# A change to a kernel

A Trainium2 kernel in raw Bass for eight cores. Each change is traced through the code before it is run; then its result is given, and at the end why.

## The inputs

From the reference program:

~~~python
D_MODEL = 1024
BATCH = 1
SEQ = 512
DEPTH = 1
DEC_BATCH = 1
DEC_SEQ = 32
PAST_LEN = 1024
CHUNK = 64
EPS = 1e-6
H_A = 8
Q_LORA = 384
KV_LORA = 256
NOPE = 64
ROPE = 32
V_A = 64
ROPE_THETA = 10000.0
Q_BLOCK = 128
MLA_SCALE = (NOPE + ROPE) ** -0.5
H_B = 8
DH_B = 64
BAND_PREV = 8
BAND = (BAND_PREV + 1) * CHUNK
WINDOW_B = BAND_PREV * CHUNK
REL_CLIP = 256
BAND_SCALE = DH_B ** -0.5
PEER_HEADS = 8
N_KEYS = 128
N_EXPERTS = N_KEYS * N_KEYS
D_KEY = 256
TOPK = 16
PEER_BLOCK = 128
PLE_DIM = 256
IN_SPLITS = (Q_LORA, KV_LORA, ROPE, H_B * DH_B, H_B * DH_B, H_B * DH_B, D_MODEL, D_MODEL)
IN_COLS = sum(IN_SPLITS)
kernel_name = "hybrid_mla_band_peer_stream_step"
_drawn_inputs = setup_inputs
def setup_inputs(seed: int = 0) -> dict:
    key = jax.random.key(seed)
    ks = iter(jax.random.split(key, 40))
    nrm = lambda shape, s=1.0: jax.random.normal(next(ks), shape, jnp.float32) * s
    gain = lambda shape: 1.0 + nrm(shape, 0.05)
    wb = min(WINDOW_B, PAST_LEN)
    return {
        "x_prompt": nrm((BATCH, SEQ, D_MODEL)),
        "x_sample": nrm((DEC_BATCH, DEC_SEQ, D_MODEL)),
        "cache_latent": nrm((DEPTH, DEC_BATCH, PAST_LEN, KV_LORA)),
        "cache_krope": nrm((DEPTH, DEC_BATCH, PAST_LEN, ROPE)),
        "cache_band_k": nrm((DEPTH, DEC_BATCH, wb, H_B, DH_B)),
        "cache_band_v": nrm((DEPTH, DEC_BATCH, wb, H_B, DH_B)),
        "p_prompt": nrm((DEPTH, BATCH, SEQ, PLE_DIM)),
        "p_sample": nrm((DEPTH, DEC_BATCH, DEC_SEQ, PLE_DIM)),
        "g_mix": gain((DEPTH, D_MODEL)),
        "w_in": nrm((DEPTH, D_MODEL, IN_COLS), D_MODEL ** -0.5),
        "g_q_lora": gain((DEPTH, Q_LORA)),
        "g_kv_lora": gain((DEPTH, KV_LORA)),
        "w_uq": nrm((DEPTH, Q_LORA, H_A * (NOPE + ROPE)), Q_LORA ** -0.5),
        "w_uk": nrm((DEPTH, KV_LORA, H_A, NOPE), KV_LORA ** -0.5),
        "w_uv": nrm((DEPTH, KV_LORA, H_A, V_A), KV_LORA ** -0.5),
        "rel_bias": nrm((DEPTH, H_B, 2 * REL_CLIP + 1), 0.1),
        "w_a_proj": nrm((DEPTH, H_A * V_A, D_MODEL), (H_A * V_A) ** -0.5),
        "w_b_proj": nrm((DEPTH, H_B * DH_B, D_MODEL), (H_B * DH_B) ** -0.5),
        "w_out": nrm((DEPTH, D_MODEL, D_MODEL), D_MODEL ** -0.5),
        "g_ffn": gain((DEPTH, D_MODEL)),
        "w_query": nrm((DEPTH, D_MODEL, PEER_HEADS * D_KEY), D_MODEL ** -0.5),
        "sub_keys": nrm((DEPTH, PEER_HEADS, 2, N_KEYS, D_KEY // 2), (D_KEY // 2) ** -0.5),
        "expert_u": nrm((DEPTH, N_EXPERTS, D_MODEL), D_MODEL ** -0.5),
        "expert_v": nrm((DEPTH, N_EXPERTS, D_MODEL), 0.5),
        "g_ple": gain((DEPTH, D_MODEL)),
        "w_ple_gate": nrm((DEPTH, D_MODEL, D_MODEL), D_MODEL ** -0.5),
        "w_ple_proj": nrm((DEPTH, PLE_DIM, D_MODEL), PLE_DIM ** -0.5),
        "g_final": gain((D_MODEL,)),
    }
def setup_inputs(seed=0):
    import zlib
    import numpy as np
    out = dict(_drawn_inputs(seed))
    spreads = {}
    factors = {'g_q_lora': 4.268, 'rel_bias': 3.13, 'g_ple': 6.317}
    for name, (base, spread) in spreads.items():
        noise = np.random.default_rng([zlib.crc32(name.encode()), seed]).standard_normal(out[name].shape)
        drawn = base * np.exp(spread * noise) if base else spread * noise
        out[name] = __import__('jax').numpy.asarray(drawn.astype(out[name].dtype))
    for name, factor in factors.items():
        out[name] = (out[name] * factor).astype(out[name].dtype)
    return out
~~~

## The kernel

This version passes the check below. Parts that the changes do not touch are left out, as marked.

~~~python
from contextlib import ExitStack
import numpy as np
import concourse.bass as bass
from concourse import mybir
F32 = mybir.dt.float32
F32R = mybir.dt.float32r
U32 = mybir.dt.uint32
ALU = mybir.AluOpType
ACT = mybir.ActivationFunctionType
AXX = mybir.AxisListType.X
AXXY = mybir.AxisListType.XY
CORES = 8
P = 128
D = 1024
KD = D // P
SEQ, SAMP, PAST = 512, 32, 1024
T = SEQ + SAMP
H2 = T // 2
CH = SEQ // CORES
OS = SAMP // CORES
R = CH + OS
OWN = SEQ - CH
QL, KVL, NOPE, ROPE = 384, 256, 64, 32
HEADS, PAIRS = 8, 4
# ... lines 25 to 30 left out
WIN = 512
# ... lines 32 to 38 left out
TT = 5
# ... lines 40 to 47 left out
PANELS = [("latent", 1), ("bk", 3), ("cq", 2), ("gate0", 4), ("up", 0), ("gate1", 1), ("bq", 2), ("gate2", 4), ("gate3", 1),
          ("bv", 0), ("mla_cache", 2), ("uv_bias", 4), ("band_cache", 3), ("a_proj", 1), ("b_proj", 0), ("out0", 2),
# ... lines 50 to 52 left out
USED = {"latent": [("lat_out", 5), ("squared", KD)], "cq": [("cq_out", 1)], "gate0": [("gate_out", 1)], "up": [("qlat_out", 4)],
        "gate1": [("gate_out", 2)], "bq": [("bq_out", 1)], "gate2": [("gate_out", 3)], "gate3": [("gate_out", 4)],
        "bk": [("bandK_out", 2 * PAIRS)], "bv": [("bandV_out", TT)], "mla_cache": [("sample_mixed", 1)],
# ... lines 56 to 59 left out
HALF = D // 2
GATE_PARTS = (slice(0, 352), slice(352, HALF))
# ... lines 62 to 71 left out
def schedule():
# ... lines 73 to 88 left out
    steps = both("query", 0) + [("rows", 0)] + both("score", 0) + both("repeat", 0) + [("norm", 0)]
# ... lines 90 to 95 left out
def rows_of(t):
    return P if t < TT - 1 else SAMP
# ... lines 98 to 100 left out
        last = nc.tensor.matmul(out, lhs, rhs, start=j == 0, stop=j == n - 1)
    return last
def layer(nc, d):
    with ExitStack() as outer:
        named = {}
        def S(name):
            if name not in named:
                named[name] = outer.enter_context(nc.semaphore(name))
            return named[name]
        def sb(c, name, shape, dtype=F32):
            return c.enter_context(nc.sbuf_tensor(name, shape, dtype))
        ps = outer.enter_context(nc.psum_tensor("banks", [P, 8, 512], F32))
# ... lines 113 to 121 left out
        with ExitStack() as c:
            h_low = sb(c, "h_low", [P, KD, T], F32R)
            with ExitStack() as first:
                rot = sb(first, "rot", [P, TT, 2 * ROPE])
                rope_k = sb(first, "rope_k", [P, TT, 2 * ROPE])
# ... lines 127 to 143 left out
            bandV = sb(c, "bandV", [P, TT, HEADS * 64])
            lat = sb(c, "lat", [P, TT, LATU])
            rcol = sb(c, "rcol", [P, 8])
# ... lines 147 to 150 left out
            kr4 = sb(c, "kr4", [P, TT, P])
# ... lines 152 to 181 left out
            h_high = sb(c, "h_high", [P, KD, T], F32R)
            w_high = sb(c, "w_high", [P, KD, 512], F32R)
        with ExitStack() as c:
            ple1 = sb(c, "ple1", [P, KD, HALF])
# ... lines 186 to 211 left out
            g_fin = sb(c, "g_fin", [R, D])
            g_fin2 = sb(c, "g_fin_halves", [P, HALF])
            y_sample = sb(c, "y_sample", [P, D])
            x = sb(c, "x_sample", [R, D])
            x2 = sb(c, "x_halves", [P, HALF])
            pT = sb(c, "pT", [P, 2, R])
# ... lines 218 to 223 stand in the diff
            spent = qT[:, :, :, :].rearrange("p j s r -> p (j s r)")
            value2 = hfT[:, :, :].rearrange("p c t -> p (c t)")[:, 0:HALF]
            hpT, gate2 = spent[:, 0:HALF].rearrange("p (c t) -> p c t", c=KD), spent[:, HALF:2 * HALF]
            square2, y2 = buf[:, 0, 0:HALF], gate2
            gate_sample = repS
        def slot_in(name):
# ... lines 230 to 237 left out
        mcT, mc = panel("mla_cache", NC, PAST), panel("mla_cache", PAST // P, KVL, 2048)
        uv = panel("uv_bias", NC, 512)
        bias = panel("uv_bias", PAIRS, SEQ, 1024)
        bcK, bcV = panel("band_cache", PAIRS, WIN), panel("band_cache", 4, 512, 2048)
        ple_gate = [panel("ple0", KD, HALF), ple1]
        steps = schedule()
# ... lines 244 to 249 stand in the diff
            return x_in[c // 2][:, c % 2, :]
        def squared(c):
            return square[:, c if c < 2 else 1 + (c - 1) % 3, :]
        B_AT = [(b, slice(j * R, (j + 1) * R)) for b, n in ((2, 4), (3, 2), (4, 2)) for j in range(n)]
        OUT_AT = [(b, slice(j * R, (j + 1) * R)) for b, n in ((6, 4), (7, 2), (0, 1), (1, 1)) for j in range(n)]
        def columns(bank, n, width=R):
            return ps[:, bank, 0:n * width].rearrange("p (m t) -> p m t", m=n)
        def halves(i):
            return slice(i * H2, (i + 1) * H2)
# ... lines 259 to 264 left out
        with nc.Block("layer") as block:
            @block.sync
            def _(sp):
                def load(tile, name, sem):
                    sp.dma_start(tile, d[name]).then_inc(S(sem), 16)
                def load_panel(name):
                    before = [n for n, s in PANELS if s == SLOT_OF[name]]
                    if name != before[0]:
                        for sem, value in USED[before[before.index(name) - 1]]:
                            sp.wait_ge(S(sem), value)
                    width = 3072 if name == "uv_bias" else d[name].shape[1]
                    sp.dma_start(ring[:, SLOT_OF[name], 0:width], d[name][:, 0:width]).then_inc(slot_in(name)[0], 16)
                def load_half(name, n):
                    cut = slice(SLOT // 2 * n, SLOT // 2 * (n + 1))
                    sem, value = HALVES[name][n]
                    sp.wait_ge(S(sem), value)
                    sp.dma_start(ring[:, SLOT_OF[name], cut], d[name][:, cut]).then_inc(slot_in(name)[0], 16)
                load(gain[:, :], "gains", "gain_in")
                latent_rows = d["latent"].rearrange("p (c n) -> p c n", c=KD)
                for i in range(4):
                    sp.dma_start(x_in[i], d["xT"][:, 2 * i:2 * i + 2, :]).then_inc(S(f"x_in{i}"), 16)
                    cut = slice(2 * i, 2 * i + 2)
                    sp.dma_start(latw[:, cut, :], latent_rows[:, cut, 0:LATU]).then_inc(S(f"x_in{i}"), 16)
                half = W_CUT * 512
                sp.dma_start(ring[:, SLOT_OF["bk"], 0:half], d["bk"][:, 0:half]).then_inc(S("bk_first_in"), 16)
                load(const[:, :], "consts", "const_in")
                sp.dma_start(ring[:, SLOT_OF["bk"], half:2 * half], d["bk"][:, half:2 * half]).then_inc(slot_in("bk")[0], 16)
                for name in ("cq", "gate0"):
                    load_panel(name)
                load(rope_k[:, :, :], "rope_k", "rope_in")
                load(rope_q[:, :], "rope_q", "rope_in")
                load(gkv[:, :], "gkv", "rope_in")
                sp.wait_ge(S("squared"), KD)
                sp.wait_ge(S("high_ready"), KD)
                sp.wait_ge(S("tail_ready"), KD)
                sp.wait_ge(S("low_ready"), KD)
                for name in ("up", "gate1", "bq"):
                    load_panel(name)
                load(krS[:, 0:PAST], "cache_krT", "tables_in")
                load(mask[:, :], "mask", "tables_in")
                sp.dma_start(xT[:, :, :], d["xT"][:, :, OWN:OWN + R]).then_inc(S("tables_in"), 16)
                for name in ("gate2", "gate3", "bv"):
                    load_panel(name)
                sp.wait_ge(S("pool_step"), 9)
                for a in range(4):
                    first = 3072 + BANDR * a
                    sp.dma_start(biasS[SR * a:SR * (a + 1), 0:BANDR], d["uv_bias"][0:SR, first:first + BANDR]).then_inc(S("bias_in"), 16)
                sp.dma_start(biasS[0:SR, BANDR:BANDR + SAMP], d["uv_bias"][0:SR, 3072 + WIN:3072 + BANDK]).then_inc(S("bias_in"), 16)
                sp.wait_ge(S("latent_ready"), TT)
                sp.dma_start(d["o_latent"][0:CH, :], lat[CH:P, 3, 0:KVL]).then_inc(S("own_out"), 16)
                sp.dma_start(d["o_latent"][CH:R, :], lat[0:OS, 4, 0:KVL]).then_inc(S("own_out"), 16)
                sp.wait_ge(S("krope_ready"), 1)
                sp.dma_start(d["o_krope"][0:CH, :], kr4[CH:P, 3, 0:ROPE]).then_inc(S("own_out"), 16)
                sp.dma_start(d["o_krope"][CH:R, :], kr4[0:OS, 4, 0:ROPE]).then_inc(S("own_out"), 16)
                sp.dma_start(d["o_kept"], d["band_kept"]).then_inc(S("results_out"), 16)
                for name in ("mla_cache", "uv_bias", "band_cache", "a_proj"):
                    load_panel(name)
# ... lines 322 to 337 stand in the diff
                load_panel("query1")
                load(g_fin[:, :], "g_fin", "last_in")
                load(pT[:, :, :], "pT", "last_in")
                load(g_fin2[:, :], "g_fin2", "last_in")
                for name in ("query2", "query3", "ple0"):
                    load_panel(name)
                sp.wait_ge(S("sample_y_ready"), 1)
                sp.dma_start(d["o_y"][sr, :], y_sample[sr, :]).then_inc(S("results_out"), 16)
                sp.wait_ge(S("y_ready"), 1)
                for n in range(2):
                    sp.dma_start(d["o_y"][0:CH, HALF * n:HALF * (n + 1)], y2[CH * n:CH * (n + 1), :]).then_inc(S("results_out"), 16)
                sp.wait_ge(S("results_out"), 64)
            @block.gpsimd
            def _(pool):
# ... lines 352 to 364 left out
                for c in range(KD):
                    pool.wait_ge(S(f"x_in{c // 2}"), 32)
                    nc.gpsimd.tensor_scalar(h_tail[:, c, :], x_of(c)[:, OWN:T], gain[:, G_MIX + c:G_MIX + c + 1], None, ALU.mult
                                            ).then_inc(S("tail_ready"), 1)
                for n, name in ((2, "bk"), (4, "bv")):
                    pool.wait_ge(S("high_ready"), KD + n)
                    if name == "bv":
                        pool.wait_ge(S("bandV_out"), 1)
                    nc.gpsimd.tensor_tensor(low(name)[:, POOL_CUT:KD, :], panel(name, KD, 512)[:, POOL_CUT:KD, :],
                                            w_high[:, POOL_CUT:KD, :].bitcast(F32), ALU.subtract).then_inc(S("tail_ready"), 1)
                pool.wait_ge(S("tables_in"), 16 * 3)
                pool.wait_ge(S("bandV_out"), TT)
# ... lines 377 to 405 left out
            def _(pe):
# ... lines 407 to 413 left out
                for c in range(KD):
                    pe.wait_ge(S("lat_high_ready" if c > 1 else "lat_first_ready"), max(1, c // 2))
                    pe.wait_ge(S("high_ready"), c + 1)
                    for t in range(TT - 1):
                        nc.tensor.matmul(ps[:, 2 + t, 0:LATU], h_high[:, c, t * P:(t + 1) * P], lat_high[:, c, :],
                                         start=c == 0, stop=False)
                    pe.wait_ge(S("low_ready"), c + 1)
                    for t in range(TT - 1):
                        nc.tensor.matmul(ps[:, 2 + t, 0:LATU], h_low[:, c, t * P:(t + 1) * P], lat_high[:, c, :],
                                         start=False, stop=False)
                    pe.wait_ge(S("lat_low_ready"), c // 2 + 1)
                    for t in range(TT - 1):
                        last = nc.tensor.matmul(ps[:, 2 + t, 0:LATU], h_high[:, c, t * P:(t + 1) * P], lat_low[:, c, :],
# ... lines 427 to 429 left out
                pe.wait_ge(S("tail_ready"), KD)
# ... lines 431 to 437 left out
                for j, first, (t0, m) in [(i, 0, (i * P, P)) for i in range(TT - 1)] + [(TT - 1, 32 * a, (SEQ, SAMP)) for a in range(4)]:
# ... lines 439 to 444 left out
                def two_tiles(bank, at, w, col, rows, start, stop):
                    for n in range(2):
                        last = nc.tensor.matmul(ps[64 * n:64 * n + 64, bank, at], w[:, col + 64 * n:col + 64 * n + 64], rows,
                                                start=start, stop=stop)
                    return last
                def column_out(bank, w, rows, m, first=0):
                    for c in range(rows.shape[1]):
                        last = two_tiles(bank, slice(m * R, (m + 1) * R), w[:, c, :], first + m * P, rows[:, c, :],
                                         c == 0, c == rows.shape[1] - 1)
                    return last
                def columns_out(bank, w, rows, n, first=0):
                    for m in range(n):
                        last = column_out(bank, w, rows, m, first)
                    return last
                def band_keys(i, n):
                    b, half = i // 2, i % 2
                    out, f, t = ps[:, 1 - half, 0:H2], slice(b * P, (b + 1) * P), halves(half)
                    if n == 0:
                        if i == 0:
                            pe.wait_ge(S("high_ready"), KD + 2)
                        if i == 1:
                            pe.wait_ge(S("rooted"), 2)
                        if i >= 2:
                            pe.wait_ge(S("bandK_in"), i - 1)
                        for c in range(KD):
                            nc.tensor.matmul(out, w_high[:, c, f], h_high[:, c, t], start=c == 0, stop=False)
                    if n == 1:
                        for c in range(KD):
                            nc.tensor.matmul(out, w_high[:, c, f], h_low[:, c, t], start=False, stop=False)
                    if n == 2:
                        for c in range(KD):
                            if i == 0 and c in (0, W_CUT):
                                pe.wait_ge(S("low_ready"), KD + (1 if c == 0 else 2))
                            if i == 0 and c == POOL_CUT:
                                pe.wait_ge(S("tail_ready"), KD + 1)
                            last = nc.tensor.matmul(out, low("bk")[:, c, f], h_high[:, c, t], start=False, stop=c == KD - 1)
                        last.then_inc(S("bandK_out"), 1)
                def keys_beside(i, bank, w, rows, n, between=None):
                    for m in range(n):
# ... lines 484 to 487 left out
                        if m == 0:
                            yield
                        last = column_out(bank, w, rows, m)
                    yield last
                def gate_beside(i, gate, bank, between=None):
                    by = keys_beside(i, bank, panel(f"gate{gate}", KD, 512), hn, 4, between)
# ... lines 494 to 516 stand in the diff
                    w = panel("bv", KD, 512)
                    for c in range(KD):
                        for a in range(4):
                            last = nc.tensor.matmul(ps[32 * a:32 * a + SAMP, 1, 0:P], h_tail[:, c, SEQ - OWN:T - OWN],
                                                    w[:, c, a * P:(a + 1) * P], start=c == 0, stop=c == KD - 1)
                    last.then_inc(S("bandV_out"), 1)
                for n in range(3):
# ... lines 524 to 534 left out
                pe.wait_ge(S("lat_in"), TT)
# ... lines 536 to 552 left out
                for f in range(NC):
                    for j in range(PAIRS):
                        for hh in range(2):
                            r = slice(64 * hh, 64 * hh + 64)
# ... lines 557 to 565 left out
                pe.wait_ge(S("latent_ready"), TT)
# ... lines 567 to 603 left out
                def turn_prob(j, bank):
                    for b in range(4):
                        last = turned(ps[:, bank, b * P:(b + 1) * P], prob[:, j, b * P:(b + 1) * P], P)
                    last.then_inc(S("prob_turned"), 1)
# ... lines 608 to 625 left out
                for j in range(PAIRS):
                    two = slice(2 * j, 2 * j + 2)
                    for f in range(NC):
                        nc.tensor.matmul(ps[:, MLA_BANK[j], :], qlP[:, f, two, :].rearrange("p h t -> p (h t)"), cT[:, f, :],
                                         start=f == 0, stop=False)
                for j in range(PAIRS):
                    r = slice(ROPE * j, ROPE * (j + 1))
# ... lines 633 to 639 stand in the diff
                for n in range(2):
                    for a in range(4):
                        nc.tensor.matmul(ps[32 * a:32 * a + SR, 3, 0:KVL], probTS[0][:, 2 * a + n, :], mc[:, 2 * a + n, :],
# ... lines 643 to 649 stand in the diff
                for p in range(PAIRS):
                    for a in range(4):
                        nc.tensor.matmul(ps[32 * a:32 * a + SR, 7, 0:BANDR], qbS[:, SR * p:SR * (p + 1)],
# ... lines 653 to 678 stand in the diff
                    if j == 2:
                        pe.wait_ge(S("sample_weighed"), 2)
                    if j == 3:
                        pe.wait_ge(S("oS_in"), 1)
                    for hh in range(2):
                        r = slice(64 * hh, 64 * hh + 64)
                        last = nc.tensor.matmul(ps[r, j, :], qbT[r, j, :], bandK[r, j, 0:SEQ], start=True, stop=True)
# ... lines 686 to 689 left out
                pe.wait_ge(S("probT_even_in"), 2)
                pe.wait_ge(S("probT_odd_in"), 2)
# ... lines 692 to 696 left out
                for j in range(2):
                    pe.wait_ge(S("band_ready"), j + 1)
                    pe.wait_ge(S("biased"), 4 + j)
                    turn_prob(j, 2 + j)
# ... lines 701 to 703 left out
                for hd in range(HEADS):
                    r = slice(64 * (hd % 2), 64 * (hd % 2) + 64)
# ... lines 706 to 708 left out
                for j in range(2, PAIRS):
                    pe.wait_ge(S("band_ready"), j + 1)
                    pe.wait_ge(S(("probT_even_in", "probT_odd_in")[j % 2]), 3)
                    turn_prob(j, 2 + j % 2)
                pe.wait_ge(S("oS_in"), 2)
                pe.wait_ge(S("probT_even_in"), 4)
                pe.wait_ge(S("probT_odd_in"), 4)
                for hd in range(HEADS):
                    r = slice(64 * (hd % 2), 64 * (hd % 2) + 64)
                    last = accumulate(nc, ps[r, 7, (hd // 2) * CH:(hd // 2 + 1) * CH],
                                      [(bandV[:, b, hd * 64:(hd + 1) * 64], probT[:, b, hd * CH:(hd + 1) * CH]) for b in range(4)])
# ... lines 720 to 750 left out
                def rows_in(sample):
                    if not sample:
                        pe.wait_ge(S("x_ready"), 4)
                    for c in range(KD // 2):
                        for n in range(2):
                            if sample:
                                out, rows = ps[sr, 4 + n, c * P:(c + 1) * P], xT[:, 4 * n + c, CH:R]
                            else:
                                out, rows = ps[64 * n:64 * n + 64, 0, c * P:(c + 1) * P], xT[:, 4 * n + c, 0:CH]
                            nc.tensor.matmul(out, rows, const[:, C_IDENT:C_IDENT + P], start=c == 0, stop=False)
# ... lines 761 to 782 left out
                def query_of(j):
# ... lines 784 to 787 left out
                    for m in range(4):
                        for c in range(KD):
                            if j == 0 and m == 0:
                                pe.wait_ge(S("hfT_in"), c + 1)
                            last = two_tiles(2 + j % 2, slice(m * R, (m + 1) * R), w[:, c, :], m * P, hfT[:, c, :],
                                             c == 0, c == KD - 1)
                    last.then_inc(S("query_out"), 1)
                def scores(u):
                    if u == 0:
                        pe.wait_ge(S("ffn_in"), 16)
                    if u >= 2:
                        pe.wait_ge(S("score_in"), u - 1)
                    if u != SAMPLE_UNIT:
                        j = pair_of(u)
                        pe.wait_ge(S("qT_in"), j + 1)
                        for hh in range(2):
                            r = slice(64 * hh, 64 * hh + 64)
                            for s in range(2):
                                last = nc.tensor.matmul(ps[r, 6 + u % 2, s * NK:(s + 1) * NK],
                                                        qT[:, j, s, r], keys[:, 2 * (2 * j + hh) + s, :],
                                                        start=True, stop=True)
                    else:
                        pe.wait_ge(S("qTS_in"), PAIRS)
                        for s in range(2):
                            last = accumulate(nc, ps[0:SR, 6 + u % 2, s * NK:(s + 1) * NK],
                                              [(qTS[:, s, SR * hd:SR * (hd + 1)], keys[:, 2 * hd + s, :]) for hd in range(HEADS)])
                    last.then_inc(S("route_scored"), 1)
                def value():
                    pe.wait_ge(S("last_in"), 16 * 5)
                    pe.wait_ge(S("ffn_rooted"), 1)
                    for c in range(2):
                        for n in range(2):
                            last = nc.tensor.matmul(ps[64 * n:64 * n + 64, 1, :], pT[:, c, 0:CH], ple_proj[:, c, HALF * n:HALF * (n + 1)],
                                                    start=c == 0, stop=c == 1)
                    last.then_inc(S("ple_value_out"), 1)
                def sample_step(j):
                    if j == 1:
# ... lines 825 to 831 left out
                        for c in range(2):
                            for a in range(4):
                                last = nc.tensor.matmul(ps[32 * a:32 * a + OS, 1, 0:2 * P], pT[:, c, sr],
                                                        ple_proj[:, c, 2 * P * a:2 * P * (a + 1)], start=c == 0, stop=c == 1)
# ... lines 836 to 848 left out
                for step in steps:
# ... lines 850 to 853 left out
                    elif step[0] == "rows":
# ... lines 855 to 882 left out
                    if len(items) - SPLIT - KEEP_UP < i <= len(items) - SPLIT:
                        for n in range(2):
                            nc.tensor.matmul(ps[:, 5, :], const[:, C_IDENT:C_IDENT + P], ple_proj[:, n, 0:HALF], start=True, stop=True)
# ... lines 886 to 908 left out
            def _(act):
                def copy(out, src, sem, scale=1.0):
                    nc.scalar.activation(out, src, ACT.Copy, scale=scale).then_inc(S(sem), 1)
# ... lines 912 to 927 left out
                for i in range(4):
                    act.wait_ge(S(f"x_in{i}"), 32)
                    for c in (2 * i, 2 * i + 1):
                        nc.scalar.activation(h_high[:, c, :], x_of(c), ACT.Copy, scale=gain[:, G_MIX + c:G_MIX + c + 1]
                                             ).then_inc(S("high_ready"), 1)
# ... lines 933 to 939 left out
                for cut in (slice(0, W_CUT), slice(W_CUT, KD)):
                    act.wait_ge(*((S("bk_first_in"), 16) if cut.start == 0 else slot_in("bk")))
                    nc.scalar.activation(w_high[:, cut, :], panel("bk", KD, 512)[:, cut, :], ACT.Copy).then_inc(S("high_ready"), 1)
# ... lines 943 to 945 left out
                root(rcol[:, 0:TT], ps[:, 7, 300:300 + TT], D, "rooted")
                act.wait_ge(S("pool_step"), 1)
                act.wait_ge(S("inverted"), 1)
                for t in range(TT):
                    act.wait_ge(S("lat_out"), t + 1)
                    n = rows_of(t)
                    if t < TT - 1:
                        copy(lat[:, t, :], ps[:, 2 + t, 0:LATU], "lat_in", rcol[:, t:t + 1])
                    else:
                        for a in range(4):
                            r = slice(32 * a, 32 * a + SAMP)
                            part = nc.scalar.activation(lat[0:SAMP, t, LATQ * a:LATQ * (a + 1)], ps[r, 2 + t, 0:LATQ], ACT.Copy,
                                                        scale=rcol[r, t:t + 1])
# ... lines 959 to 968 left out
                copy(rope_t[:, :, :], columns(6, 2), "rope_turned")
# ... lines 970 to 975 left out
                copy(qnT[:, :, :], columns(3, PAIRS), "qnT_in")
                sigmoid(1, 5)
                for i in (0, 2):
                    act.wait_ge(S("qlat_out"), i + 1)
                    for tile, cols, sem in ((qlP, slice(0, CH), "qlP_in"), (qlS, slice(CH, R), "qlS_in")):
                        copy(tile[:, i // 2].rearrange("p (a h) t -> p h a t", h=2)[:, i % 2],
                             columns((6, 7, 2, 3)[i], 4)[:, :, cols], sem)
                act.wait_ge(S("bq_out"), 1)
                copy(qbT[:, :, :], columns(4, PAIRS)[:, :, 0:CH], "qbT_in", BAND_SCALE)
                for f in range(NC):
                    act.wait_ge(S("c_turned"), f + 1)
                    copy(cT[:, f, :], ps[:, 5 + f, :], "cT_in")
                act.wait_ge(S("c_turned"), 4)
                copy(krT[:, :], ps[:, 2, :], "cT_in")
                sigmoid(2, 3)
                act.wait_ge(*slot_in("bv"))
                act.wait_ge(S("bandK_out"), 2 * PAIRS)
                for cut in (slice(0, W_CUT), slice(W_CUT, KD)):
# ... lines 994 to 1002 stand in the diff
                for a in range(4):
                    copy(bandV[0:SAMP, TT - 1, a * P:(a + 1) * P], quarter[32 * a:32 * a + SAMP, :], "bandV_in")
                act.wait_ge(S("sample_peaked"), 1)
                nc.scalar.activation(probS[:, :], ps[:, 3, 0:MLAR + SAMP], ACT.Exp, bias=merge[:, 0, 1:2], scale=MLA_SCALE,
                                     accum_out=merge[:, 0, 2:3]).then_inc(S("mla_exp"), 1)
                for j in range(PAIRS):
                    act.wait_ge(S("mla_peaked"), j + 1)
                    nc.scalar.activation(prob[:, j, :], prob[:, j, :], ACT.Exp, bias=small[:, 24 + j:25 + j], scale=MLA_SCALE,
                                         accum_out=small[:, 32 + j:33 + j]).then_inc(S("mla_exp"), 1)
# ... lines 1012 to 1026 stand in the diff
                even_in(0)
                even_in(2)
                def band_softmax(j):
                    act.wait_ge(S("band_peaked"), j + 1)
                    nc.scalar.activation(prob[:, j, :], prob[:, j, :], ACT.Exp, bias=small[:, 24 + j:25 + j],
                                         accum_out=small[:, 32 + j:33 + j]).then_inc(S("band_exp"), 1)
                for j in range(2):
                    band_softmax(j)
                for f in range(NC):
                    act.wait_ge(S("o_out"), f + 1)
                    copy(oL[:, f, :, 0:CH], ps[:, 4 + f, :].rearrange("p (h t) -> p h t", h=HEADS), "oL_in")
# ... lines 1038 to 1040 left out
                copy(probT[:, :, 0:P], ps[:, 2, :].rearrange("p (b r) -> p b r", b=4), "probT_even_in")
                act.wait_ge(S("oA_out"), 1)
                copy(oAT[:, :, :], columns(5, PAIRS), "oAT_in")
                act.wait_ge(S("prob_turned"), PAIRS + 3)
                copy(probT[:, :, 2 * P:3 * P], ps[:, 2, :].rearrange("p (b r) -> p b r", b=4), "probT_even_in")
                act.wait_ge(S("oB_out"), 1)
                copy(oBT[:, :, 0:CH], columns(7, PAIRS, CH), "oB_in")
                fetch_table(ACT.Sqrt, 0)
                def sample_step(j):
# ... lines 1050 to 1056 left out
                    if j == 5:
                        act.wait_ge(S("sample_inverted"), 4)
                        act.wait_ge(S("sample_gate_out"), 1)
                        for a in range(4):
                            r = slice(32 * a, 32 * a + OS)
# ... lines 1062 to 1067 left out
                for step in steps:
                    j = step[1]
                    if step[0] == "query_copy":
                        act.wait_ge(S("query_out"), j + 1)
                        by_head = ps[:, 2 + j % 2, 0:4 * R].rearrange("p (h s t) -> p h s t", h=2, s=2)
                        copy(qT[:, j, :, :].rearrange("p s (h t) -> p h s t", h=2), by_head[:, :, :, 0:CH], "qT_in")
                        act.wait_ge(S("pool_step"), 11)
                        copy(qTS[:, :, 72 * j:72 * j + 72].rearrange("p s (h x) -> p h s x", x=36)[:, :, :, 0:OS],
                             by_head[:, :, :, CH:R], "qTS_in")
                    elif step[0] == "score_copy":
# ... lines 1078 to 1081 left out
                        copy(score[0:n, :, :], ps[0:n, 6 + j % 2, 0:2 * NK].rearrange("p (s k) -> p s k", s=2), "score_in")
# ... lines 1083 to 1086 left out
                    elif step[0] == "repeat_copy":
                        act.wait_ge(S("rep_out"), j + 1)
                        copy((rep, repS)[j][:, :].rearrange("p (n m) -> p n m", n=2), ps[:, 4:6, :], "rep_in")
                    elif step[0] == "value_copy":
                        act.wait_ge(S("ple_value_out"), 1)
                        copy(value2[:, :], ps[:, 1, :], "ple_value_in")
# ... lines 1093 to 1107 left out
                for n in range(2):
                    cols = slice(HALF // 2 * n, HALF // 2 * (n + 1))
# ... lines 1110 to 1125 left out
            def _(dve):
# ... lines 1127 to 1142 left out
                for c in range(KD):
                    dve.wait_ge(S("high_ready"), c + 1)
                    nc.vector.scalar_tensor_tensor(h_low[:, c, :], x_of(c), gain[:, G_MIX + c:G_MIX + c + 1],
                                                   h_high[:, c, :].bitcast(F32), ALU.mult, ALU.subtract
                                                   ).then_inc(S("low_ready"), 1)
# ... lines 1148 to 1154 left out
                def values_low(name, n):
                    if name == "bv":
                        dve.wait_ge(S("bandV_out"), 1)
                    for m, cut in enumerate((slice(0, W_CUT), slice(W_CUT, POOL_CUT))):
                        dve.wait_ge(S("high_ready"), KD + n + m)
                        tensor_tensor(low(name)[:, cut, :], panel(name, KD, 512)[:, cut, :], w_high[:, cut, :].bitcast(F32),
                                      ALU.subtract).then_inc(S("low_ready"), 1)
                def band_key(i):
                    dve.wait_ge(S("bandK_out"), i + 1)
                    tensor_tensor(bandK[:, i // 2, halves(i % 2)], ps[:, 1 - i % 2, 0:H2], rstd[:, i % 2, :], ALU.mult
                                  ).then_inc(S("bandK_in"), 1)
                values_low("bk", 1)
                dve.wait_ge(S("rooted"), 3)
                nc.vector.reciprocal(rcol[:, 0:TT], rcol[:, 0:TT]).then_inc(S("inverted"), 1)
                nc.vector.reciprocal(rstd[:, 1, :], rstd[:, 1, :]).then_inc(S("inverted"), 1)
                dve.wait_ge(S("inverted"), 2)
                dve.wait_ge(S("tail_ready"), KD)
# ... lines 1172 to 1181 left out
                for t in range(TT):
# ... lines 1183 to 1195 left out
                tensor_tensor(kr4[:, :, :].rearrange("p t (a r) -> p t a r", a=4),
                              rot[:, :, 0:ROPE].unsqueeze(2).to_broadcast([P, TT, 4, ROPE]),
                              rot[:, :, ROPE:2 * ROPE].unsqueeze(2).to_broadcast([P, TT, 4, ROPE]), ALU.add
# ... lines 1199 to 1215 left out
                for i in (1, 3):
                    dve.wait_ge(S("qlat_out"), i + 1)
                    for tile, cols, sem in ((qlP, slice(0, CH), "qlP_in"), (qlS, slice(CH, R), "qlS_in")):
# ... lines 1219 to 1223 left out
                for hh in range(2):
                    r = slice(64 * hh, 64 * hh + 64)
                    tensor_scalar(qbS[r, :].rearrange("p (a x) -> p a x", x=40)[:, :, OS * hh:OS * (hh + 1)],
                                  ps[r, 4, 0:PAIRS * R].rearrange("p (a t) -> p a t", a=PAIRS)[:, :, CH:R], BAND_SCALE, None, ALU.mult
                                  ).then_inc(S("qbS_in"), 1)
                dve.wait_ge(S("c_turned"), 3)
                dve.wait_ge(S("tables_in"), 16 * 3)
                tensor_copy(cTs[:, :, :], columns(7, NC, SAMP)).then_inc(S("cTs_in"), 1)
# ... lines 1232 to 1238 stand in the diff
                after()
                done(tensor_copy(same_row[:, SR:P].rearrange("p (a r) -> p a r", a=3),
                                 same_row[:, 0:SR].unsqueeze(1).to_broadcast([P, 3, SR])))
                def latent_peak(j):
                    dve.wait_ge(S("scored"), j + 2)
                    done(tensor_tensor(prob[:, j, :], ps[:, (5, 6, 7, 2)[j], :], mask[:, :], ALU.add))
# ... lines 1245 to 1247 left out
                    tensor_scalar(small[:, 24 + j:25 + j], small[:, 48 + j:49 + j], MLA_SCALE, None, ALU.mult
                                  ).then_inc(S("mla_peaked"), 1)
# ... lines 1250 to 1271 left out
                done(nc.vector.tensor_reduce(merge[:, 0, 0:1], ps[:, 3, 0:MLAR + SAMP], AXX, ALU.max, negate=True))
                after()
                tensor_scalar(merge[:, 0, 1:2], merge[:, 0, 0:1], MLA_SCALE, None, ALU.mult).then_inc(S("sample_peaked"), 1)
                for j in range(PAIRS):
                    latent_peak(j)
                dve.wait_ge(S("probS_turned"), 1)
# ... lines 1278 to 1283 stand in the diff
                peaks_apart(0, 4)
                dve.wait_ge(S("band_scored"), 1)
                dve.wait_ge(S("bias_in"), 16 * 5)
                tensor_tensor(probS[:, 0:BANDR + SAMP], ps[:, 7, 0:BANDR + SAMP], biasS[:, :], ALU.add).then_inc(S("biased"), 1)
                dve.wait_ge(S("biased"), 1)
                done(nc.vector.tensor_reduce(merge[:, 1, 0:1], probS[:, 0:BANDR + SAMP], AXX, ALU.max, negate=True))
# ... lines 1290 to 1302 left out
                def odd_in(j):
                    dve.wait_ge(S("prob_turned"), j + 1)
                    tensor_copy(probT[:, :, j * P:(j + 1) * P], ps[:, 6, :].rearrange("p (b r) -> p b r", b=4)
                                ).then_inc(S("probT_odd_in"), 1)
# ... lines 1307 to 1332 left out
                def band_odd_in(j):
                    dve.wait_ge(S("prob_turned"), PAIRS + j + 1)
                    tensor_copy(probT[:, :, j * P:(j + 1) * P], ps[:, 3, :].rearrange("p (b r) -> p b r", b=4)
                                ).then_inc(S("probT_odd_in"), 1)
# ... lines 1337 to 1342 left out
                for hh in range(2):
                    r = slice(64 * hh, 64 * hh + 64)
# ... lines 1345 to 1350 left out
                for n, (first, end) in enumerate(((0, 4), (4, 6), (6, KD))):
                    rows = slice(first, end)
                    dve.wait_ge(S("b_out"), n + 1)
                    done(tensor_tensor(gateT[:, 1, rows, :], gateT[:, 1, rows, :], columns((2, 3, 4)[n], end - first), ALU.mult))
                    after()
                    tensor_tensor(mergedT[:, rows, :], gateT[:, 0, rows, :], gateT[:, 1, rows, :], ALU.add).then_inc(S("merged"), 1)
# ... lines 1357 to 1362 left out
                for n, (first, end) in enumerate(((0, 4), (4, 6), (6, 7), (7, KD))):
                    rows = slice(first, end)
                    tensor_tensor(xT[:, rows, :], xT[:, rows, :], columns((6, 7, 0, 1)[n], end - first), ALU.add
# ... lines 1366 to 1384 left out
                def eight(first):
                    ks = slice(first, first + 8)
# ... lines 1387 to 1432 left out
                def route(u):
                    n = routed_rows(u)
                    r = slice(0, n)
# ... lines 1436 to 1498 left out
                def sample_step(j):
                    if j == 0:
                        dve.wait_ge(S("expert_used"), items.index((SAMPLE_UNIT + 1, 0)))
                        for n in range(2):
                            cols = slice(HALF * n, HALF * (n + 1))
# ... lines 1504 to 1512 left out
                    if j == 6:
                        dve.wait_ge(S("sample_value_out"), 1)
                        for a in range(4):
                            cols = slice(2 * P * a, 2 * P * (a + 1))
# ... lines 1517 to 1520 left out
                        for n in range(2):
                            cols = slice(HALF * n, HALF * (n + 1))
                            tensor_tensor(x[sr, cols], x[sr, cols], gate_sample[sr, cols], ALU.add).then_inc(S("sample_added"), 1)
                    if j == 8:
# ... lines 1525 to 1527 left out
                        dve.wait_ge(S("last_in"), 16 * 5)
# ... lines 1529 to 1564 left out
                for k in range(4):
                    cols = slice(P * k, P * (k + 1))
# ... lines 1567 to 1597 left out
def kernel(**inputs):
# ... lines 1599 to 1612 left out
    for n, j in (("bq", 3), ("bk", 4), ("bv", 5)):
# ... lines 1614 to 1624 left out
    for i in range(2):
        cols = slice(512 * i, 512 * i + 512)
        every[f"out{i}"], every[f"ple{i}"] = tiled(v["w_out"][0][:, cols]), tiled(v["w_ple_gate"][0][:, cols])
    every["ple1"] = every["ple1"].reshape(P, KD, HALF)
    for i in range(4):
        every[f"query{i}"] = tiled(v["w_query"][0][:, 512 * i:512 * i + 512])
    every["ple_proj"] = tiled(v["w_ple_proj"][0]).reshape(P, 2, D)
    every["keys"] = v["sub_keys"][0].transpose(3, 0, 1, 2).reshape(P, 2 * HEADS, NK)
    every["uv"] = np.concatenate([v["expert_u"][0], v["expert_v"][0]], 1)
    bk, bv = v["cache_band_k"][0, 0].reshape(WIN, 512), v["cache_band_v"][0, 0].reshape(WIN, 512)
    every["band_cache"] = np.concatenate([tiled(np.ascontiguousarray(bk.T)), tiled(bv)], 1)
# ... lines 1636 to 1660 left out
    kept = np.concatenate([bk[SAMP:], bv[SAMP:]])
    maps = []
    for core in range(CORES):
# ... lines 1664 to 1666 left out
        rows = np.concatenate([own, ownS])
        m = dict(every)
        m["xT"] = x_all[order].T.reshape(KD, P, T).transpose(1, 0, 2)
        m["x_own"] = x_all[rows]
        m["pT"] = p_all[rows].T.reshape(2, P, R).transpose(1, 0, 2)
# ... lines 1672 to 1674 left out
        turned = np.zeros((TT * P, 2 * ROPE), np.float32)
        turned[:T] = table[order]
        m["rope_k"] = turned.reshape(TT, P, 2 * ROPE).transpose(1, 0, 2)
        m["rope_q"] = table[rows]
# ... lines 1679 to 1710 left out
~~~

## The check

Each version is built for the chip and then run in the instruction-level simulator with its race detector on. The run must end, and the outputs must be finite and agree with the reference within bounds. A version can fail by a data race, a semaphore race, a deadlock, NaN or inf, wrong values, a read of memory that it has not written, or a refusal by the build. The simulator fills memory that was never written with NaN and refuses most reads of bytes that still belong to an earlier tile.

## Change 1, to the kernel above

~~~diff
--- before.py
+++ after.py
@@ -218,6 +218,7 @@
             buf = sb(c, "expert_rows", [P, BUFS, 2 * D])
             rep = sb(c, "hf_rep", [P, D])
             repS = sb(c, "hf_repS", [P, D])
+            sb(c, "spare_columns", [P, 24])
             keys = sb(c, "keys", [P, 2 * HEADS, NK])
             ple_proj = sb(c, "ple_proj", [P, 2, D])
             spread = y_sample[:, :].rearrange("p (c t) -> p c t", c=KD)
@@ -244,6 +245,7 @@
         items = [s[1:] for s in steps if s[0] == "pick"]
         sr = slice(CH, R)
         W_CUT, POOL_CUT = KD // 2, KD - 2
+        V_BANK, V_ORDER = (0, 1, 5, 6), (2, 3, 0, 1)
         def low(name):
             return ring_low[:, SLOT_OF[name], 0:KD * 512].rearrange("p (k n) -> p k n", k=KD)
         def x_of(c):
@@ -322,16 +324,18 @@
                 sp.wait_ge(S("bandK_in"), 2 * PAIRS)
                 sp.dma_start(d["o_bk"], bandK[:, :, OWN:OWN + R]).then_inc(S("own_out"), 16)
                 load_half("out0", 0)
+                sp.wait_ge(S("home_spent"), 1)
+                load(ple1[:, :, :], "ple1", "last_in")
                 load_half("out0", 1)
                 load_half("out1", 0)
+                sp.wait_ge(S("home_spent"), 2)
+                load(keys[:, :, :], "keys", "ffn_in")
+                load(ple_proj[:, :, :], "ple_proj", "last_in")
                 load_panel("b_proj")
                 sp.wait_ge(S("bandV_in"), TT + 3)
                 sp.dma_start(d["o_bv"][0:CH, :], bandV[CH:P, 3, :]).then_inc(S("own_out"), 16)
                 sp.dma_start(d["o_bv"][CH:R, :], bandV[0:OS, 4, :]).then_inc(S("own_out"), 16)
                 load_half("out1", 1)
-                load(keys[:, :, :], "keys", "ffn_in")
-                load(ple1[:, :, :], "ple1", "last_in")
-                load(ple_proj[:, :, :], "ple_proj", "last_in")
                 load_panel("query0")
                 sp.wait_ge(S("prob_turned"), 2 * PAIRS)
                 sp.wait_ge(S("own_out"), 16 * 7)
@@ -494,23 +498,30 @@
                     next(by)
                     await_panel(f"gate{gate}")
                     next(by).then_inc(S("gate_out"), 1)
-                def band_values(t):
-                    rows, out = slice(t * P, (t + 1) * P), ps[:, t % 2, :]
-                    pe.wait_ge(S("bandV_in"), 4 + max(0, t - 1))
-                    if t == 0:
-                        pe.wait_ge(S("bandK_in"), 2 * PAIRS)
-                        pe.wait_ge(S("high_ready"), KD + 4)
-                    for c in range(KD):
-                        nc.tensor.matmul(out, h_high[:, c, rows], w_high[:, c, :], start=c == 0, stop=False)
-                    for c in range(KD):
-                        nc.tensor.matmul(out, h_low[:, c, rows], w_high[:, c, :], start=False, stop=False)
-                    for c in range(KD):
-                        if t == 0 and c in (0, W_CUT):
-                            pe.wait_ge(S("low_ready"), KD + (3 if c == 0 else 4))
-                        if t == 0 and c == POOL_CUT:
-                            pe.wait_ge(S("tail_ready"), KD + 2)
-                        last = nc.tensor.matmul(out, h_high[:, c, rows], low("bv")[:, c, :], start=False, stop=c == KD - 1)
-                    last.then_inc(S("bandV_out"), 1)
+                def band_values(n, t):
+                    rows, out = slice(t * P, (t + 1) * P), ps[:, V_BANK[t], :]
+                    if n == 0:
+                        if t == 0:
+                            pe.wait_ge(S("bandV_in"), 4)
+                            pe.wait_ge(S("bandK_in"), 2 * PAIRS)
+                            pe.wait_ge(S("high_ready"), KD + 4)
+                        if t >= 2:
+                            pe.wait_ge(S("mla_peaked"), t - 1)
+                        for c in range(KD):
+                            last = nc.tensor.matmul(out, h_low[:, c, rows], w_high[:, c, :], start=c == 0, stop=False)
+                    if n == 1:
+                        for c in range(KD):
+                            last = nc.tensor.matmul(out, h_high[:, c, rows], w_high[:, c, :], start=False, stop=False)
+                    if n < 2 and t == TT - 2:
+                        last.then_inc(S("home_spent"), 1)
+                    if n == 2:
+                        for c in range(KD):
+                            if t == V_ORDER[0] and c in (0, W_CUT):
+                                pe.wait_ge(S("low_ready"), KD + (3 if c == 0 else 4))
+                            if t == V_ORDER[0] and c == POOL_CUT:
+                                pe.wait_ge(S("tail_ready"), KD + 2)
+                            last = nc.tensor.matmul(out, h_high[:, c, rows], low("bv")[:, c, :], start=False, stop=c == KD - 1)
+                        last.then_inc(S("bandV_out"), 1)
                 def sample_values():
                     await_panel("bv")
                     pe.wait_ge(S("bandK_in"), 2 * PAIRS - 1)
@@ -633,7 +644,8 @@
                     nc.tensor.matmul(ps[:, MLA_BANK[j], :], qrP[r, :, :].rearrange("p h t -> p (h t)"), krT[r, :],
                                      start=False, stop=True).then_inc(S("scored"), 1)
                 turn_sample(3, 2, MLAR, "mla_exp")
-                band_values(0)
+                for t in range(TT - 1):
+                    band_values(0, t)
                 pe.wait_ge(S("gate_in"), 4)
                 join_step(0, 0, 4)
                 pe.wait_ge(S("probTS_in"), 1)
@@ -643,7 +655,8 @@
                                          start=n == 0, stop=n == 1 and a > 0)
                 nc.tensor.matmul(ps[0:SR, 3, 0:KVL], probTS[0][0:SAMP, KB - 1, :], lat[0:SAMP, 4, 0:KVL], start=False, stop=True
                                  ).then_inc(S("sample_mixed"), 1)
-                band_values(1)
+                for t in range(2):
+                    band_values(1, t)
                 join_step(0, 1, 4)
                 await_panel("band_cache")
                 pe.wait_ge(S("mla_peaked"), 3)
@@ -653,26 +666,28 @@
                                          bcK[:, p, BANDR * a:BANDR * (a + 1)], start=p == 0, stop=p == PAIRS - 1)
                 accumulate(nc, ps[0:SR, 7, BANDR:BANDR + SAMP], [(qbS[:, SR * p:SR * (p + 1)], bandK[:, p, SEQ:T]) for p in range(PAIRS)])
                 no_new_keys(7, BANDR).then_inc(S("band_scored"), 1)
-                band_values(2)
+                for t in range(2, 4):
+                    band_values(1, t)
                 join_step(0, 2, 4)
                 pe.wait_ge(S("mla_peaked"), 4)
                 join_step(1, 0, 2)
-                band_values(3)
+                for t in V_ORDER[:2]:
+                    band_values(2, t)
                 join_step(1, 1, 2)
                 turn_sample(7, 1, BANDR, "band_exp")
-                for j in range(2):
-                    pe.wait_ge(S("mla_ready"), j + 1)
-                    turn_prob(j, 5 + j)
+                for t in V_ORDER[2:]:
+                    band_values(2, t)
                 join_step(1, 2, 2)
                 pe.wait_ge(S("probTS_in"), 2)
-                pe.wait_ge(S("bandV_in"), 4)
                 for a in range(4):
                     nc.tensor.matmul(ps[32 * a:32 * a + SR, 7, :], probTS[1][:, a, :], bcV[:, a, :], start=True, stop=a > 0)
                 nc.tensor.matmul(ps[0:SR, 7, :], probTS[1][0:SAMP, 4, :], bandV[0:SAMP, 4, :], start=False, stop=True
                                  ).then_inc(S("sample_mixed"), 1)
-                for j in range(2, PAIRS):
+                pe.wait_ge(S("bandV_in"), 4 + 2)
+                for j in range(PAIRS):
                     pe.wait_ge(S("mla_ready"), j + 1)
-                    pe.wait_ge(S(("probT_even_in", "probT_odd_in")[j % 2]), 1)
+                    if j >= 2:
+                        pe.wait_ge(S(("probT_even_in", "probT_odd_in")[j % 2]), 1)
                     turn_prob(j, 5 + j % 2)
                 pe.wait_ge(S("bandV_in"), TT + 3)
                 for j in range(PAIRS):
@@ -994,9 +1009,10 @@
                     nc.scalar.activation(w_high[:, cut, :], panel("bv", KD, 512)[:, cut, :], ACT.Copy).then_inc(S("high_ready"), 1)
                 sigmoid(3, 4)
                 fetch_table(ACT.Exp, 0)
-                def values_in(t):
-                    act.wait_ge(S("bandV_out"), t + 2)
-                    copy(bandV[:, t, :], ps[:, t % 2, :], "bandV_in", rcol[:, t:t + 1])
+                def values_in(n):
+                    act.wait_ge(S("bandV_out"), n + 2)
+                    t = V_ORDER[n]
+                    copy(bandV[:, t, :], ps[:, V_BANK[t], :], "bandV_in", rcol[:, t:t + 1])
                 act.wait_ge(S("bandV_out"), 1)
                 copy_step(quarter[:, :], ps[:, 1, 0:P], rcol[:, TT - 1:TT])
                 after()
@@ -1012,15 +1028,15 @@
                 def range_weight(n, scale):
                     act.wait_ge(S("peak_apart"), n + 1)
                     nc.scalar.activation(merge[:, n, 4:5], merge[:, n, 3:4], ACT.Exp, scale=scale).then_inc(S("range_weight"), 1)
-                values_in(0)
-                values_in(1)
                 range_weight(0, MLA_SCALE)
                 act.wait_ge(S("sample_peaked"), 2)
                 nc.scalar.activation(probS[:, 0:BANDR + SAMP], probS[:, 0:BANDR + SAMP], ACT.Exp, bias=merge[:, 1, 0:1],
                                      accum_out=merge[:, 1, 2:3]).then_inc(S("band_exp"), 1)
+                values_in(0)
+                values_in(1)
+                range_weight(1, 1.0)
                 values_in(2)
                 values_in(3)
-                range_weight(1, 1.0)
                 def even_in(j):
                     act.wait_ge(S("prob_turned"), j + 1)
                     copy(probT[:, :, j * P:(j + 1) * P], ps[:, 5, :].rearrange("p (b r) -> p b r", b=4), "probT_even_in")
@@ -1232,7 +1248,6 @@
                 tensor_copy(krS[:, PAST:MLAK], ps[:, 7, NC * SAMP:(NC + 1) * SAMP]).then_inc(S("cTs_in"), 1)
                 band_key(6)
                 band_key(7)
-                values_low("bv", 3)
                 dve.wait_ge(S("const_in"), 16)
                 done(nc.vector.tensor_reduce(same_row[:, 0:SR], const[:, C_IDENT:C_IDENT + P].rearrange("p (a r) -> p r a", a=4),
                                              AXX, ALU.add))
@@ -1278,6 +1293,7 @@
                 tensor_copy(probTS[0][:, 0:KB - 1, :].rearrange("p (a k) r -> p k a r", k=2),
                             ps[:, 3, 0:2 * P].rearrange("p (k a r) -> p k a r", k=2, a=4))
                 tensor_copy(probTS[0][0:SAMP, KB - 1, :], ps[0:SAMP, 3, MLAR:MLAR + SR]).then_inc(S("probTS_in"), 1)
+                values_low("bv", 3)
                 join_peaks(0, 4)
                 for j in range(PAIRS):
                     scale(j, prob[:, j, :], "mla")
~~~

### Trace

1. The hunks, in order.
 - `spare_columns`, [P, 24] fp32, 96 bytes per partition, goes before `keys` and `ple_proj`.
 - `V_BANK = (0, 1, 5, 6)` and `V_ORDER = (2, 3, 0, 1)` are new.
 - SP loads `ple1` after `home_spent` 1, and `keys` and `ple_proj` after `home_spent` 2. All three formerly followed the wait on `bandV_in` TT+3.
 - `band_values(n, t)` has three passes: `h_low*w_high`, `h_high*w_high`, `h_high*low("bv")`. It increments `home_spent`.
 - The PE sequence is rearranged and all `turn_prob` calls for the latent part move later.
 - ACT `values_in(n)` follows `V_ORDER`; range weights and the band exp are reordered.
 - DVE `values_low("bv", 3)` moves behind the `probTS_in` 1 increment.

2. Are the four PSUM sums kept intact? Pass 0 has `start=c == 0` once in each of banks 0, 1, 5, 6. Passes 1 and 2 use `start=False`, and only pass 2 ends with `stop`. Each [128, 512] fp32 output fills exactly one 2 KiB bank. The Trainium skill's PSUM page says a first matmul clears bits only in its own bank, so four open groups in four banks do not disturb each other. `join_step` is called with banks 4 and 2. The printed sample matmuls between the passes use banks 3 and 7. Sums intact.

3. Are the banks free at pass 0?
 - t=0, bank 0: `bandK_in` 8 covers the last DVE read of the key banks.
 - t=1, bank 1: `bandV_in` 4 follows the four copies out of `quarter`, which was itself copied from bank 1.
 - t=2, bank 5: `mla_peaked` 1 follows `latent_peak(0)`, which read bank 5.
 - t=3, bank 6: `mla_peaked` 2 follows the read of bank 6.
 All four are covered.

4. Is each value bank drained before reuse? `bandV_out` is 1 after the sample values. Pass 2 runs t=2, 3, 0, 1 and gives 2, 3, 4, 5. `values_in(0)` waits for 2 and copies tile 2 from bank 5; `values_in(1)` waits for 3 and copies tile 3 from bank 6; then tiles 0 and 1 from banks 0 and 1. `turn_prob(0, 5)` and `turn_prob(1, 6)` come after `bandV_in` 6, which is 4 sample copies plus these two. The last use needs TT+3 = 8. The removed `bandV_in` 4 wait before reading `bandV[0:SAMP, 4, :]` is implied by the one at pass 0, t=0. Counts agree.

5. Could the reordering deadlock? Pass 2 needs `low_ready` KD+4 from DVE. `values_low` follows `probTS_in`, whose producer needs the sample softmax, and PE issued `turn_sample(3, ...)` before pass 0. PE's wait for `probTS_in` 1 therefore does not need `values_low`. ACT performs the band exp and `values_in(0)` and `values_in(1)` before waiting for `peak_apart` 2. PE has issued tiles 2 and 3 and `join_step(1, 1, 2)` by then. PE waits for `bandV_in` 6, which ACT reaches before `range_weight(1, 1.0)`. The bodies of `join_step` and `join_peaks` are left out; no printed cycle appears.

6. SP counts. `last_in` still gets `ple1`, `ple_proj`, `g_fin`, `pT`, `g_fin2`: 5 loads, matching the waits for `16 * 5`. `ffn_in` gets `keys`, matching 16. `home_spent` rises at pass 0, t=3 and pass 1, t=3 only, values 1 and 2, both on one in-order engine. SP's next panels are needed by PE only later, and `band_cache`, needed before pass 1's last tile, was already issued. No stall here.

7. Memory under `ple1`. It is the first buffer of the second context, as `h_low` is of the first, so they share a start. `ple1` takes 8*512*4 = 16384 bytes and `h_low` 8*544*4 = 17408. Thus `ple1` lies wholly in `h_low`. PE's last printed read of `h_low` is pass 0, t=3, which carries `home_spent` 1. PE matmuls complete in program order by the skill's tensor engine page. This load is covered.

8. Memory under `keys` and `ple_proj`. Their sizes are 2048 and 2048 floats, 8192 + 8192 = 16384 bytes, equal to `w_high` (8*512*4). At `home_spent` 2, pass 2 still reads `h_high` but no longer `w_high`. So the early load is sound only if the pair avoids `h_high`; the 96-byte spacer right before `keys` is consistent with placing it at the start of `w_high`. The intermediate allocations are left out, so the exact address cannot be totalled. With that placement, `ple_proj` covers `w_high[:, 4:8, :]`.

9. Who else reads `w_high`? PE is not the only one. DVE reads chunks 0:4 and 4:6 in `values_low("bv", 3)`. Pool reads chunks 6:8: `w_high[:, POOL_CUT:KD, :].bitcast(F32), ALU.subtract).then_inc(S("tail_ready"), 1)`. Does `home_spent` 2 imply these are finished? PE's waits for the subtraction results are `low_ready` KD+3, KD+4 and `tail_ready` KD+2, all in the `if n == 2` branch, which PE reaches only after issuing pass 1, t=3.

10. Can another line close it? For DVE, `values_low` precedes `join_peaks(0, 4)`, and PE's `join_step(0, 1, 4)` before pass 1's last tiles may wait for that result; the left-out body decides. For Pool, the subtraction starts once `high_ready` is KD+4 and `bandV_out` is 1. Its next printed waits are `tables_in` and `bandV_out` TT, and TT needs pass 2. So its only visible completion signal before the early load is `tail_ready` KD+2, which neither SP nor pass 0 or 1 waits for. SP's own `tail_ready` wait is only KD. Formerly the loads came behind `bandV_in` 8, hence behind pass 2 and its `tail_ready` wait. That ordering left with the move.

11. Consequence: SP may write the `ple_proj` bytes while nothing orders Pool's read of the old weights before them. Pool probably finishes early in time, but no printed semaphore chain proves it. The same gap stands for DVE if `join_step` does not wait.

12. Weighing. Arithmetic, banks and counts hold, and no deadlock appears. The weak place is SP's load after `home_spent` 2, signalled by PE alone over a buffer that Pool also reads. It depends on the unprinted layout. The likely first failure is a data race reported between the `ple_proj` DMA write and Pool's subtraction read.

Verdict before the run: it fails with a data race (chance of passing: 36 in 100).

### Result

The version failed with a data race.

~~~text
RaceCondition: Single-core race (core 0)
WRITE(ple_proj) without proper synchronization with prior op READ(w_high) which is Pool instruction #24, but this WRITE is only synchronized with Pool instructions through #23. The current op is SDMA packets on HWDGE queue of SP (qSPDynamicHW) engines 0,1,2,3,4,5,6,7,8,9,10,11,12,13,14,15 (#46 on engine 0).
Prior Instruction I-187 :  PL TensorTensor wait:S[bandV_out]>=1 out=[dt.float32r@ring_low_set+3072:[[20480, 128], [1, 1024]]] in=[dt.float32@ring_set+3072:[[20480, 128], [1, 1024]], dt.float32@w_high_set+3072:[[4096, 128], [1, 1024]]] op=AluOpType.subtract  update:S[tail_ready]++1
Current Instruction I-120 :  SP DMACopy out=[dt.float32@ple_proj_set:[[2048, 128], [1, 2048]]] in=[dt.float32@in_ple_proj_set:[[2048, 128], [1, 2048]]] queue=qSPDynamicHW mode=Copy oob_is_err=True cce_op=AluOpType.bypass single_packet=False ant_dge_precooked=True  update:S[last_in]+=16
~~~

## Trying a fix

Steps 10 and 11 found this. The message's WRITE(ple_proj) is I-120 behind `home_spent` 2; READ(w_high) is I-187, Pool #24, columns 3072 to 4095, signalled only by `tail_ready` KD+2. SP must wait there, and for DVE's equal reads, `low_ready` KD+4.

~~~diff
--- before.py
+++ after.py
@@ -330,4 +330,6 @@
                 load_half("out1", 0)
                 sp.wait_ge(S("home_spent"), 2)
+                sp.wait_ge(S("low_ready"), KD + 4)
+                sp.wait_ge(S("tail_ready"), KD + 2)
                 load(keys[:, :, :], "keys", "ffn_in")
                 load(ple_proj[:, :, :], "ple_proj", "last_in")
~~~

`tail_ready` KD+2 is raised by the reported Pool read, and `low_ready` KD+4 by the last DVE subtraction, so both loads follow every printed read of `w_high`. The subtractions need the `bv` panel and `bandV_out` 1, both due before these loads, so no cycle is seen. `last_in` and `ffn_in` keep their totals. The main risk is a second race that the first one hid, in left-out lines or beneath the moved value passes. Chance of passing: 79 in 100.

The patched version passed the check.

The run confirms that the two waits remove the race and bring no deadlock; the patched version was not run on a chip. The `tail_ready` wait orders the reported pair. The loads of `keys` and `ple_proj` now wait for the same counts that PE awaits inside the first tile of pass 2, but they still need neither its end nor `bandV_in` TT+3. No version with the `tail_ready` wait alone was run, so the run does not prove the `low_ready` wait necessary: the left-out `join_step` may already order those reads.

## Why change 1 failed

The deciding rule, that a DMA's write needs proper synchronization with another engine's earlier read of the same bytes, comes from the message. `home_spent` 2 follows PE's own reads of `w_high` and whatever PE waited for before them; PE waits for Pool's `bv` subtraction only in the `n == 2` branch, after that signal. Before the change, the loads stood behind `bandV_in` TT+3, hence behind PE's `tail_ready` wait.

The overview page of the Trainium skill calls unsynchronised concurrent access a real hazard. If the DMA lands early, Pool subtracts wrong weights on a chip; the timing there is not run.

The trace in hindsight. The forecast was right. Step 9 decided it by naming Pool as a second reader of `w_high`, and step 10 by finding `tail_ready` KD+2 unwaited before the load. The counts in steps 4 and 6 hold when recounted. Step 1 overstates one move: of the latent `turn_prob` calls only those for `j` 0 and 1 move later, since those for 2 and 3 already stood behind the sample's band mixing; the verdict does not turn on it.

The result settles the layout doubt of step 8 for `ple_proj`: it overlaps the chunks that Pool reads. The DVE doubt rests on the unprinted `join_step`; the message does not name that pair, and the patched version adds a wait for it.

To carry over. When a DMA into reused bytes is moved ahead of an old wait, list every engine that reads the old buffer, and check that the waits left before the DMA, taken together, follow each of those reads, directly or through a chain, and not only the reads of the engine that signals.
